# TensorE products rolled into a hardware loop with per-evacuation semaphores, plus a re-laid-out tail for one late result

A Trainium2 kernel in Tile, reviewed for correctness before it was run.

## The reference

~~~python
import numpy as np
def setup_inputs():
    batch, n_heads, seq_t, seq_s, channels = 8, 12, 512, 512, 64
    return {
        "x": np.random.randn(batch, n_heads, seq_t, channels).astype(np.float32),
        "y": np.random.randn(batch, n_heads, seq_s, channels).astype(np.float32),
    }
def reference(x: np.ndarray, y: np.ndarray) -> np.ndarray:
    return np.einsum('bhtc,bhsc->bhts', x, y).astype(np.float32)
import numpy as _np_drawn
_drawn = setup_inputs
def setup_inputs():
    _np_drawn.random.seed(105514959)
    return _drawn()
~~~

## The kernel before

This version passed the check below.

~~~python
from contextlib import ExitStack
import concourse.bass as bass
import concourse.tile as tile
from concourse import bass_utils, mybir
from concourse._compat import with_exitstack
@with_exitstack
def kernel_body(
    ctx: ExitStack,
    tc: tile.TileContext,
    x: bass.AP,
    y: bass.AP,
    out: bass.AP,
):
    nc = tc.nc
    B, H, T, C = x.shape
    _, _, S, _ = y.shape
    P = 128
    G = 16
    Q = P // G
    R = T // Q
    NG = B * H // G
    NH = 2 * NG
    V = G // 4
    K = 8
    E = R // K
    D = 32
    SLOTS = 5
    SPLIT = 36
    W = S // 2
    fp32 = mybir.dt.float32
    bf16 = mybir.dt.bfloat16
    u32 = mybir.dt.uint32
    COPY = mybir.ActivationFunctionType.Copy
    assert C == 2 * D and S == T and R == 2 * D and Q * V == D
    xv = x.rearrange("b h t c -> (b h t c)").rearrange("(g p n) -> g p n", p=P, n=R * C)
    yv = y.rearrange("b h t c -> (b h t c)").rearrange("(g p n) -> g p n", p=P, n=R * C)
    ov = out.rearrange("b h t s -> (b h t s)").rearrange(
        "(o u h q n) -> o h q u n", u=2, h=V, q=Q * E, n=K * S
    )
    sb = ctx.enter_context(tc.tile_pool(name="sb", bufs=1))
    ps = ctx.enter_context(tc.tile_pool(name="ps", bufs=1, space=bass.MemoryType.PSUM))
    slots = [sb.tile([P, K * S], fp32, name=f"slot{i}") for i in range(SLOTS)]
    xks = [sb.tile([P, R, C], bf16, name=f"xk{i}") for i in range(NG - 1)]
    ybs = [[sb.tile([P, R // 2 * D], u32, name=f"yb{h}{i}") for i in range(NG - 1 + h)] for h in range(2)]
    xbs = [sb.tile([P, K * E * D], u32, name=f"xb{half}") for half in range(2)]
    xTs = [sb.tile([P, K * D * E], u32, name=f"xT{i}") for i in range(2)]
    yTs = [sb.tile([P, D * R // 2], u32, name=f"yT{i}") for i in range(2)]
    pms = [ps.tile([P, 4, S], fp32, name=f"pm{i}") for i in range(2)]
    engines = {"act": nc.scalar, "dve": nc.vector, "pool": nc.gpsimd, "pe": nc.tensor, "sp": nc.sync}
    sems, ticks, known, snaps, writer, readers = {}, {}, {e: {} for e in engines}, {}, {}, {}
    def need(name, points):
        best = {}
        for p, v in points:
            if known[name].get(p, 0) < v:
                best[p] = max(best.get(p, 0), v)
        for p, v in list(best.items()):
            if any(snaps[q, w].get(p, 0) >= v for q, w in best.items() if q != p):
                del best[p]
        for p, v in best.items():
            engines[name].wait_ge(sems[p], v)
            known[name][p] = v
            for q, w in snaps[p, v].items():
                known[name][q] = max(known[name].get(q, 0), w)
    def emit(name, make, reads=(), writes=(), dma=None):
        points = [writer[r] for r in (*reads, *writes) if r in writer]
        points += [v for w in writes for v in readers.get(w, ())]
        if name == "pool" and name in ticks:
            points.append((name, ticks[name]))
        need(name, points)
        p, step = (name, 1) if dma is None else (f"dma{dma}", 16)
        if p not in sems:
            sems[p] = tc.alloc_semaphore(p)
        make().then_inc(sems[p], step)
        at = (p, ticks.get(p, 0) + step)
        ticks[p] = at[1]
        snaps[at] = {**known[name], p: at[1]}
        if dma is None:
            snaps[at][name] = at[1]
        for r in reads:
            readers.setdefault(r, []).append(at)
        for w in writes:
            writer[w], readers[w] = at, []
    made_slots, loaded, later, late = [], {}, [], (V * NH - V - 1, V * NH - 1)
    in_front = ["dve", "pool", "dve", "act"]
    def copy(name, dst, src, reads, writes):
        emit(
            name,
            lambda: nc.scalar.activation(dst, src, COPY)
            if name == "act"
            else engines[name].tensor_copy(dst, src),
            reads,
            writes,
        )
    def both(i):
        return [("slot", i, 0), ("slot", i, 1)]
    def slot():
        made_slots.append(len(made_slots) % SLOTS)
        return made_slots[-1]
    def load(n):
        i = loaded[n] = slot()
        emit(
            "sp",
            lambda: nc.sync.dma_start(slots[i], (yv if n % 2 else xv)[n // 2]),
            writes=both(i),
            dma=i,
        )
    def compress(n):
        i = loaded.pop(n)
        g = n // 2
        if n % 2 == 0:
            xk = g % (NG - 1)
            dst = xks[xk].rearrange("p r c -> p (r c)")
            copy("act", dst, slots[i], both(i), [("xk", xk)])
            return
        ys = slots[i].rearrange("p (r c) -> p r c", c=C)
        for half in range(2):
            b = g % (NG - 1 + half)
            yv2 = ybs[half][b].bitcast(bf16).rearrange("p (j c w) -> p j w c", j=R // 2, w=2)
            for ch in range(2):
                copy(
                    in_front[2 * half + ch],
                    yv2[ch * 64:(ch + 1) * 64],
                    ys[half * 64:(half + 1) * 64, :, ch * D:(ch + 1) * D].rearrange(
                        "p (j w) c -> p j w c", w=2
                    ),
                    both(i),
                    [("yb", half, b, ch)],
                )
    def mix(i, name, part):
        g, half = divmod(i, 2)
        ch, u = divmod(part, 2)
        lo = half * 64 + u * D
        xk = g % (NG - 1)
        xv2 = xbs[half].bitcast(bf16).rearrange("p (k e c u) -> p k e c u", k=K, e=E, u=2)
        copy(
            name,
            xv2[part * D:(part + 1) * D, :, :, :, u],
            xks[xk][lo:lo + D, :, ch * D:(ch + 1) * D].rearrange("p (e k) c -> p k e c", k=K),
            [("xk", xk)],
            [("xb", half, part)],
        )
    def transposes(i):
        g, half = divmod(i, 2)
        b = g % (NG - 1 + half)
        emit(
            "dve",
            lambda: nc.vector.transpose(
                xTs[half].rearrange("p (k r e) -> p k e r", k=K, e=E),
                xbs[half].rearrange("p (k e c) -> p k e c", k=K, e=E),
            ),
            [("xb", half, part) for part in range(4)],
            [("xT", half)],
        )
        emit(
            "dve",
            lambda: nc.vector.transpose(
                yTs[half].rearrange("p (r j) -> p j r", r=D),
                ybs[half][b].rearrange("p (j c) -> p j c", c=D),
            ),
            [("yb", half, b, ch) for ch in range(2)],
            [("yT", half)],
        )
    def products(o, k):
        i, h = divmod(o, V)
        xT = xTs[i % 2].bitcast(bf16).rearrange("p (k h m) -> p k h m", k=K, h=V)
        yT = yTs[i % 2].bitcast(bf16)
        n = lambda j: min(S, size(o) - (k + j) * S)
        for j in range(4):
            last = nc.tensor.matmul(
                pms[k // 4][:, j, :n(j)], xT[:, k + j, h, :], yT[:, h * S:h * S + n(j)],
                start=True, stop=True,
            )
        return last
    def corner(o):
        i, h = divmod(o, V)
        xT = xTs[i % 2].bitcast(bf16).rearrange("p (k h m) -> p k h m", k=K, h=V)
        yT = yTs[i % 2].bitcast(bf16)
        kept = xks[1].bitcast(fp32).rearrange("p r c -> p (r c)")[:G, :]
        def make():
            for j in range(P // G):
                last = nc.tensor.matmul(
                    pms[0][:G, j // 2, j % 2 * W:(j % 2 + 1) * W],
                    xT[:, K - 1, h, j * G:(j + 1) * G],
                    yT[:, (h + 1) * S - W:(h + 1) * S],
                    start=True, stop=True,
                )
            return last
        emit("pe", make, [("xT", i % 2), ("yT", i % 2)], [("pm", 0)])
        copy("act", kept, pms[0].rearrange("p j s -> p (j s)")[:G, :], [("pm", 0)], [("xk", 1)])
        dst = ov[i, h].rearrange("(j a m) u n -> u m a j n", j=P // G, a=4)
        for r in range(4):
            emit(
                "sp",
                lambda: nc.sync.dma_start(
                    dst[r % 2, r // 2][:, :, K * S - W:],
                    kept[r::4].rearrange("p (j w) -> p j w", w=W),
                ),
                reads=[("xk", 1)],
                dma="corner",
            )
    def by_act(o):
        return o % 3 == 2 or o >= V * NH - V
    def size(o):
        return K * S - W if o == SPLIT else K * S
    def store(o, s):
        i, h = divmod(o, V)
        name = "act" if by_act(o) else "sp"
        emit(
            name,
            lambda: engines[name].dma_start(ov[i, h][:, :, :size(o)], slots[s][:, :size(o)]),
            reads=both(s),
            dma=s,
        )
    def result(o, s):
        for k in range(0, K, 4):
            pm = k // 4
            half = o // V % 2
            emit("pe", lambda: products(o, k), [("xT", half), ("yT", half)], [("pm", pm)])
            end = min(4 * S, size(o) - k * S)
            copy(
                "dve" if o in late else "act",
                slots[s][:, k * S:k * S + end],
                pms[pm].rearrange("p j s -> p (j s)")[:, :end],
                [("pm", pm)],
                [("slot", s, pm)],
            )
            if k == 0:
                while later:
                    store(*later.pop())
        if by_act(o):
            later.append((o, s))
        else:
            store(o, s)
        if o == SPLIT:
            corner(o)
    def prepare(i):
        if i < NH:
            transposes(i)
        if i + 1 < NH:
            for part in range(4):
                mix(i + 1, "dve", part)
    with tc.tile_critical():
        for g in range(SLOTS):
            load(g)
    with tc.tile_critical():
        for half, name in enumerate(("dve", "pool")):
            emit(
                name,
                lambda: engines[name].memset(xbs[half], 0.0),
                writes=[("xb", half, part) for part in range(4)],
            )
        front = []
        for n in range(2 * NG):
            if n == 11:
                result(3, slot())
            compress(n)
            mix(n // 4, "pool", n % 4)
            if n == 4:
                transposes(0)
            if n < 5:
                load(n + SLOTS)
            elif n in (6, 8):
                load(n // 2 + 7)
            elif n < 10:
                front.append(slot())
            if n > 7 and n < 11:
                result(n - 8, front[n - 8])
            if n == 9:
                transposes(1)
        prepare(2)
        for o in range(V, V * NH):
            result(o, slot())
            if o % V == V - 1:
                prepare(o // V + 2)
        store(*later.pop())
        need("pool", [("dmacorner", ticks["dmacorner"])])
        for i, name in enumerate(("dve", "pool", "dve", "pe", "act")):
            need(name, [(f"dma{i}", ticks[f"dma{i}"])])
_INS = ['x', 'y']
_OUTS = [((8, 12, 512, 512), 'float32')]
def kernel(**inputs):
    import numpy as _np
    import concourse.bacc as _bacc
    import concourse.tile as _tile
    from concourse import mybir as _mybir
    from concourse.bass_utils import run_bass_kernel_spmd as _run
    nc = _bacc.Bacc("TRN2", target_bir_lowering=False, num_devices=1)
    arrays, args = {}, []
    for name in _INS:
        a = _np.ascontiguousarray(inputs[name])
        if a.dtype.kind in "iu":
            a = a.astype(_np.int64)
        arrays[f"in_{name}_dram"] = a
        args.append(nc.dram_tensor(f"in_{name}_dram", a.shape, _mybir.dt.from_np(a.dtype), kind="ExternalInput").ap())
    for i, (shape, dtype) in enumerate(_OUTS):
        dt = _mybir.dt.from_np(_np.dtype(dtype))
        args.append(nc.dram_tensor(f"out_{i}_dram", shape, dt, kind="ExternalOutput").ap())
    with _tile.TileContext(nc) as tc:
        kernel_body(tc, *args)
    r = _run(nc, [arrays], core_ids=[0])
    got = tuple(r.results[0][f"out_{i}_dram"] for i in range(len(_OUTS)))
    return got[0]
~~~

## The change

The change moves all TensorE work into one six-turn loop of sixteen four-matmul groups. Its waits compare semaphores `ev0`..`ev15` and `tr0`/`tr1` with the loop counter, while ScalarE does every normal evacuation. For result 41, parts of 56 rows (u = 0, from column 1024) are recomputed from a gathered stationary operand `picked` into freed input space (`kept`), several rows to a partition, with their store split over the SP and GpSimd queues. The Python bookkeeping still derives every other wait, and it asserts that the loop's fixed waits cover what TensorE needs.

~~~diff
--- before.py
+++ after.py
@@ -24,10 +24,19 @@
     K = 8
     E = R // K
     D = 32
     SLOTS = 5
-    SPLIT = 36
-    W = S // 2
+    TURNS = NH // 2
+    SPLIT = V * NH - 2 * V + 1
+    LEFT = 6
+    N = (K - LEFT) * S
+    GROUP = 4
+    MANY = 4
+    GROUPS = MANY * LEFT // GROUP
+    BEHIND = {SPLIT: range(GROUPS // 2), SPLIT + 4: range(GROUPS // 2, GROUPS)}
+    FEW = ((0, 4, 3), (5, 8, 4), (16, 24, 4))
+    APART = Q
+    TURN = 4 * V
     fp32 = mybir.dt.float32
     bf16 = mybir.dt.bfloat16
     u32 = mybir.dt.uint32
     COPY = mybir.ActivationFunctionType.Copy
@@ -39,49 +48,68 @@
     )
     sb = ctx.enter_context(tc.tile_pool(name="sb", bufs=1))
     ps = ctx.enter_context(tc.tile_pool(name="ps", bufs=1, space=bass.MemoryType.PSUM))
     slots = [sb.tile([P, K * S], fp32, name=f"slot{i}") for i in range(SLOTS)]
-    xks = [sb.tile([P, R, C], bf16, name=f"xk{i}") for i in range(NG - 1)]
-    ybs = [[sb.tile([P, R // 2 * D], u32, name=f"yb{h}{i}") for i in range(NG - 1 + h)] for h in range(2)]
+    keep = sb.tile([P, (NG - 1) * R * D + (2 * NG - 1) * R // 2 * D], u32, name="keep")
+    xks = [
+        keep[:, i * R * D:(i + 1) * R * D].bitcast(bf16).rearrange("p (r c) -> p r c", c=C)
+        for i in range(NG - 1)
+    ]
+    y_places = [
+        keep[:, (2 * (NG - 1) + i) * R // 2 * D:(2 * (NG - 1) + i + 1) * R // 2 * D]
+        for i in range(2 * NG - 1)
+    ]
+    ybs = [y_places[:NG - 1], y_places[NG - 1:]]
+    spare = sb.tile([P, 2, D], fp32, name="spare")
     xbs = [sb.tile([P, K * E * D], u32, name=f"xb{half}") for half in range(2)]
     xTs = [sb.tile([P, K * D * E], u32, name=f"xT{i}") for i in range(2)]
     yTs = [sb.tile([P, D * R // 2], u32, name=f"yT{i}") for i in range(2)]
     pms = [ps.tile([P, 4, S], fp32, name=f"pm{i}") for i in range(2)]
     engines = {"act": nc.scalar, "dve": nc.vector, "pool": nc.gpsimd, "pe": nc.tensor, "sp": nc.sync}
     sems, ticks, known, snaps, writer, readers = {}, {}, {e: {} for e in engines}, {}, {}, {}
-    def need(name, points):
+    def need(name, points, known_by=None, held=None):
         best = {}
         for p, v in points:
             if known[name].get(p, 0) < v:
                 best[p] = max(best.get(p, 0), v)
         for p, v in list(best.items()):
             if any(snaps[q, w].get(p, 0) >= v for q, w in best.items() if q != p):
                 del best[p]
+        if known_by is not None:
+            assert all(p in dict(known_by) and v <= dict(known_by)[p] for p, v in best.items())
         for p, v in best.items():
-            engines[name].wait_ge(sems[p], v)
+            if held is not None:
+                held.append((p, v))
+            elif known_by is None:
+                engines[name].wait_ge(sems[p], v)
             known[name][p] = v
             for q, w in snaps[p, v].items():
                 known[name][q] = max(known[name].get(q, 0), w)
-    def emit(name, make, reads=(), writes=(), dma=None):
+    lanes = {"act": ("act", *(f"ev{i}" for i in range(TURN))), "dve": ("dve", "tr0", "tr1")}
+    def emit(name, make, reads=(), writes=(), dma=None, lane=None, known_by=None, held=None):
         points = [writer[r] for r in (*reads, *writes) if r in writer]
         points += [v for w in writes for v in readers.get(w, ())]
         if name == "pool" and name in ticks:
             points.append((name, ticks[name]))
-        need(name, points)
-        p, step = (name, 1) if dma is None else (f"dma{dma}", 16)
+        need(name, points, known_by, held)
+        p, step = (lane or name, 1) if dma is None else (f"dma{dma}", 16)
         if p not in sems:
             sems[p] = tc.alloc_semaphore(p)
-        make().then_inc(sems[p], step)
+        if held is not None:
+            held.append(make)
+        elif make is not None:
+            make().then_inc(sems[p], step)
         at = (p, ticks.get(p, 0) + step)
         ticks[p] = at[1]
         snaps[at] = {**known[name], p: at[1]}
         if dma is None:
-            snaps[at][name] = at[1]
+            for q in lanes.get(name, (name,)):
+                snaps[at][q] = ticks.get(q, 0)
         for r in reads:
             readers.setdefault(r, []).append(at)
         for w in writes:
             writer[w], readers[w] = at, []
-    made_slots, loaded, later, late = [], {}, [], (V * NH - V - 1, V * NH - 1)
+    made_slots, loaded, held = [], {}, {}
     in_front = ["dve", "pool", "dve", "act"]
     def copy(name, dst, src, reads, writes):
         emit(
             name,
@@ -158,92 +186,147 @@
                 ybs[half][b].rearrange("p (j c) -> p j c", c=D),
             ),
             [("yb", half, b, ch) for ch in range(2)],
             [("yT", half)],
+            lane=f"tr{half}",
         )
     def products(o, k):
-        i, h = divmod(o, V)
-        xT = xTs[i % 2].bitcast(bf16).rearrange("p (k h m) -> p k h m", k=K, h=V)
-        yT = yTs[i % 2].bitcast(bf16)
-        n = lambda j: min(S, size(o) - (k + j) * S)
-        for j in range(4):
+        half, pm = o // V % 2, k // 4
+        turn, at = divmod(2 * o + pm, TURN)
+        emit("pe", None, [("xT", half), ("yT", half)], [("pm", pm)],
+             known_by=[(f"ev{(at - 2) % TURN}", turn + 1), (f"tr{half}", turn + 1)])
+    def four(j, pm):
+        half, h = divmod(j, V)
+        xT = xTs[half].bitcast(bf16).rearrange("p (k h m) -> p k h m", k=K, h=V)
+        yT = yTs[half].bitcast(bf16)
+        for b in range(4):
             last = nc.tensor.matmul(
-                pms[k // 4][:, j, :n(j)], xT[:, k + j, h, :], yT[:, h * S:h * S + n(j)],
+                pms[pm][:, b, :], xT[:, 4 * pm + b, h, :], yT[:, h * S:(h + 1) * S],
                 start=True, stop=True,
             )
         return last
-    def corner(o):
-        i, h = divmod(o, V)
-        xT = xTs[i % 2].bitcast(bf16).rearrange("p (k h m) -> p k h m", k=K, h=V)
-        yT = yTs[i % 2].bitcast(bf16)
-        kept = xks[1].bitcast(fp32).rearrange("p r c -> p (r c)")[:G, :]
-        def make():
-            for j in range(P // G):
-                last = nc.tensor.matmul(
-                    pms[0][:G, j // 2, j % 2 * W:(j % 2 + 1) * W],
-                    xT[:, K - 1, h, j * G:(j + 1) * G],
-                    yT[:, (h + 1) * S - W:(h + 1) * S],
-                    start=True, stop=True,
-                )
-            return last
-        emit("pe", make, [("xT", i % 2), ("yT", i % 2)], [("pm", 0)])
-        copy("act", kept, pms[0].rearrange("p j s -> p (j s)")[:G, :], [("pm", 0)], [("xk", 1)])
-        dst = ov[i, h].rearrange("(j a m) u n -> u m a j n", j=P // G, a=4)
-        for r in range(4):
+    def all_products():
+        with nc.tensor.Fori(1, TURNS + 1, 1) as t:
+            for j in range(2 * V):
+                if j % V == 0:
+                    nc.tensor.wait_ge(sems[f"tr{j // V}"], t)
+                for pm in range(2):
+                    nc.tensor.wait_ge(sems[f"ev{(2 * j + pm - 2) % TURN}"], t)
+                    four(j, pm).then_inc(sems["pe"], 1)
+                for o in BEHIND:
+                    if o % (2 * V) == j:
+                        with nc.tensor.If(t == o // (2 * V) + 1):
+                            for step in held[o]:
+                                if callable(step):
+                                    step().then_inc(sems["pe"], 1)
+                                else:
+                                    nc.tensor.wait_ge(sems[step[0]], step[1])
+    kept = keep[:, :MANY * LEFT * S].bitcast(fp32)
+    runs = kept.rearrange("p (j n) -> p j n", j=MANY)
+    picked = keep[:, 3 * NG * R // 2 * D:].bitcast(bf16)[:, :MANY * LEFT * 96].rearrange(
+        "p (j k m) -> p j k m", j=MANY, k=LEFT
+    )
+    places = [[("xk", i)] for i in range(NG - 1)]
+    for i in range(0, NG - 1, 2):
+        places.append([("yb", 0, b, ch) for b in (i, i + 1) if b < NG - 1 for ch in range(2)])
+    def pick():
+        half, h = divmod(SPLIT % (2 * V), V)
+        xT = xTs[half].bitcast(bf16).rearrange("p (k h q u) -> p k h q u", k=K, h=V, u=2)
+        under = [("yb", 1, b, ch) for b in range(NG - 3, NG - 1) for ch in range(2)]
+        first = APART
+        for lo, hi, many in FEW:
+            rows = (hi - lo) * many
             emit(
-                "sp",
-                lambda: nc.sync.dma_start(
-                    dst[r % 2, r // 2][:, :, K * S - W:],
-                    kept[r::4].rearrange("p (j w) -> p j w", w=W),
+                "dve",
+                lambda: nc.vector.tensor_copy(
+                    picked[:, :many, :, 4 * lo:4 * hi:4],
+                    xT[:, K - LEFT:, h, first:first + rows, 0].rearrange("p k (j e) -> p j k e", j=many),
                 ),
-                reads=[("xk", 1)],
-                dma="corner",
-            )
-    def by_act(o):
-        return o % 3 == 2 or o >= V * NH - V
-    def size(o):
-        return K * S - W if o == SPLIT else K * S
+                [("xT", half)],
+                [("picked", lo)] + (under if lo == 0 else []),
+            )
+            first += rows
+    def pieces(o):
+        half, h = divmod(SPLIT % (2 * V), V)
+        yT = yTs[half].bitcast(bf16)
+        held[o] = []
+        for g in BEHIND[o]:
+            pm = (g - BEHIND[o][0]) % 2
+            def make(g=g, pm=pm):
+                for b in range(GROUP):
+                    j, k = divmod(g * GROUP + b, LEFT)
+                    last = nc.tensor.matmul(
+                        pms[pm][:96, b, :], picked[:, j, k, :], yT[:, h * S:(h + 1) * S],
+                        start=True, stop=True,
+                    )
+                return last
+            emit("pe", make, [("picked", lo) for lo, _, _ in FEW] + [("yT", half)], [("pm", pm)], held=held[o])
+            copy(
+                "act" if pm else "dve", kept[:96, g * GROUP * S:(g + 1) * GROUP * S],
+                pms[pm].rearrange("p j s -> p (j s)")[:96],
+                [("pm", pm)], places[g],
+            )
+        need("pe", [v for pm in range(2) for v in readers[("pm", pm)]], held=held[o])
+    def send():
+        dst = ov[SPLIT // V, SPLIT % V][:, 0, N:]
+        first = APART
+        for lo, hi, many in FEW:
+            rows = (hi - lo) * many
+            name = "pool" if lo else "sp"
+            emit(
+                name,
+                lambda: engines[name].dma_start(
+                    dst[first:first + rows].rearrange("(j e) n -> e j n", j=many),
+                    runs[4 * lo:4 * hi - 3:4, :many],
+                ),
+                reads=[w for place in places for w in place],
+                dma="side" if lo else "corner",
+            )
+            first += rows
     def store(o, s):
         i, h = divmod(o, V)
-        name = "act" if by_act(o) else "sp"
-        emit(
-            name,
-            lambda: engines[name].dma_start(ov[i, h][:, :, :size(o)], slots[s][:, :size(o)]),
-            reads=both(s),
-            dma=s,
-        )
+        to, src = ov[i, h], slots[s]
+        parts = [(to, src)]
+        if o == SPLIT:
+            parts = [(to[:, 1], src[1::2]), (to[:, 0, :N], src[0::2, :N])]
+            parts += [(to[i:APART:2, 0, N:], src[2 * i:2 * APART:4, N:]) for i in range(2)]
+        for to, src in parts:
+            emit("sp", lambda: nc.sync.dma_start(to, src), reads=both(s), dma=s)
     def result(o, s):
         for k in range(0, K, 4):
             pm = k // 4
-            half = o // V % 2
-            emit("pe", lambda: products(o, k), [("xT", half), ("yT", half)], [("pm", pm)])
-            end = min(4 * S, size(o) - k * S)
-            copy(
-                "dve" if o in late else "act",
-                slots[s][:, k * S:k * S + end],
-                pms[pm].rearrange("p j s -> p (j s)")[:, :end],
+            products(o, k)
+            emit(
+                "act",
+                lambda: nc.scalar.activation(
+                    slots[s][:, k * S:(k + 4) * S], pms[pm].rearrange("p j s -> p (j s)"), COPY
+                ),
                 [("pm", pm)],
                 [("slot", s, pm)],
-            )
-            if k == 0:
-                while later:
-                    store(*later.pop())
-        if by_act(o):
-            later.append((o, s))
-        else:
-            store(o, s)
-        if o == SPLIT:
-            corner(o)
+                lane=f"ev{(2 * o + pm) % TURN}",
+            )
+        store(o, s)
     def prepare(i):
         if i < NH:
             transposes(i)
         if i + 1 < NH:
             for part in range(4):
                 mix(i + 1, "dve", part)
     with tc.tile_critical():
+        for at in (TURN - 2, TURN - 1):
+            sems[f"ev{at}"] = tc.alloc_semaphore(f"ev{at}")
+            ticks[f"ev{at}"] = 1
+            nc.scalar.sem_inc(sems[f"ev{at}"], 1)
         for g in range(SLOTS):
             load(g)
-    with tc.tile_critical():
+        emit(
+            "pool",
+            lambda: nc.gpsimd.dma_start(
+                spare[0:17:4, :, :D // 2], xv[0, 0:5].rearrange("p (a b c) -> p a b c", a=2, c=D)[:, :, 0, :D // 2]
+            ),
+            writes=["spare"],
+            dma="side",
+        )
         for half, name in enumerate(("dve", "pool")):
             emit(
                 name,
                 lambda: engines[name].memset(xbs[half], 0.0),
@@ -269,13 +352,20 @@
                 transposes(1)
         prepare(2)
         for o in range(V, V * NH):
             result(o, slot())
+            if o in BEHIND:
+                pieces(o)
+            if o == max(BEHIND):
+                send()
             if o % V == V - 1:
                 prepare(o // V + 2)
-        store(*later.pop())
-        need("pool", [("dmacorner", ticks["dmacorner"])])
-        for i, name in enumerate(("dve", "pool", "dve", "pe", "act")):
+            if o == SPLIT - V - 1:
+                pick()
+        all_products()
+        need("pool", [("dmaside", ticks["dmaside"])])
+        need("dve", [("dmacorner", ticks["dmacorner"])])
+        for i, name in enumerate(("dve", "dve", "dve", "dve", "act")):
             need(name, [(f"dma{i}", ticks[f"dma{i}"])])
 _INS = ['x', 'y']
 _OUTS = [((8, 12, 512, 512), 'float32')]
 def kernel(**inputs):
~~~

## The check

The check is the build for the chip, then a run in the instruction-level simulator with its race detector on. The run must end, and the outputs must be finite and agree with the reference within bounds. The ways it can end:

A. it passes
B. a data race: two accesses to the same memory (SBUF, PSUM or DRAM) that nothing orders, a PSUM bank conflict among them
C. a semaphore race: a wait that different increments can meet, or an increment or clear that is not ordered with a wait and can change what the wait sees
D. deadlock or hang: instructions wait on each other for ever, whether the build finds the cycle, the simulator stops, or the run times out
E. NaN or inf turns up in an output or on the way
F. wrong values: finite, but they differ from the reference by more than the check allows
G. a read of memory that was never written or still holds another tile's data, or an access out of bounds
H. the build refuses the kernel: no space, an operand or instruction that the hardware rules do not allow, or a check of the builder such as low-precision accumulation
I. the chip stops the program with an error

## The review, before the run

**Loop counts.** Turn `t` waits `ev{(2 * j + pm - 2) % TURN}` >= t, and `tr{j // V}` >= t at j = 0 and j = 4. Each `ev` semaphore gets one increment per turn. `ev14` and `ev15` start at 1 through `sem_inc`, so j = 0 of turn t finds 1 + (t-1). Only the yT transpose carries `lane=f"tr{half}"`, so `tr0` counts one per turn. The `known_by` assertion checks the same numbers while building: `turn + 1` equals t.

**`pe` count.** The model's order is products in order of `o`, three pieces after 41, then three after 45. The loop emits the same: 41 % 8 = 1, 45 % 8 = 5, and both have `o // 8 + 1` = 6, the last turn. Product (42, 0) is tick 88 in both.

**PSUM.** `pms` fills all eight banks. Pieces use pm 0, 1, 0. The held list waits for `ev2` >= 6, then `ev3` >= 6, then the DVE copy of the first piece. It ends with waits on the last DVE and ACT readers, so product 42 needs nothing beyond its loop waits. No bank is written while it is being read.

**Dropped waits.** A store waits only on `ev(2o+1)`, and `ev(2o)` is inferred through `lanes`. PE waits on `tr` and infers the xT transpose on `dve`. Both rest on ScalarE and VectorE finishing in program order. The Trainium skill's PSUM page calls these queues strict FIFO, and the old single counters needed the same property. GpSimd keeps its explicit self-wait.

**Overlays in `keep`.**
- The `xks` fill columns 0–10239 and the y places 10240–21503.
- `kept` is 0–12287: xk 0–4 plus `ybs[0][0]` and `ybs[0][1]`. This matches `places[0..5]` at 2048 columns each.
- The last xk read is `mix(11)` and the last `ybs[0][0]` read is `transposes(10)`. Both are emitted at o = 35, and the writes start after 41 with tracked waits.
- `picked` is 18432–19583, inside `ybs[1][3]` and `ybs[1][4]`. These are exactly `under`, last read by `transposes(9)` at o = 31.
- Columns of `picked` that are never gathered hold old finite y values. Their output rows are not sent, so no NaN or unwritten read arises.

**Operand lifetime.** `pick` runs at o = 36, after `transposes(10)` at 35. Halves 12 and 13 do not exist, so `xTs[0]` and `yTs[0]` keep i = 10 through the pieces after 45.

**Layout of result 41.**
- `FEW` covers 12 + 12 + 32 = 56 rows, q = 8..63.
- The stores take u = 1 whole, u = 0 below column 1024, and q = 0..7 above it. Partition 2q matches `src[2 * i:2 * APART:4]`.
- Row `first + j*(hi-lo) + e` is gathered to column 4(lo+e) of run j, and sent from partition 4(lo+e) of run j.
- Piece column (6j+k)*512 matches `runs`, and block 2+k matches `N` = 1024. Nothing is missing or stored twice.

**DMA semaphores.** Four stores share `dma3`, but the next user (o = 46) waits for the maximum, so no partial sum can pass. `dmaside` is waited only at 48 and `dmacorner` at 16.

**Deadlock.** Every wait refers to something emitted earlier in the model, and each engine's stream follows emission order. The PE loop comes last in the text but is its own stream.

**Space and rules.** SBUF takes 209152 bytes per partition against about 212992 usable. SBUF slices with a partition step occur only in DMAs, as with the old `kept[r::4]`. Compute operands step one partition. GpSimd never touches PSUM. Its DMAs are fp32 to fp32.

**Numerics.** The operands are the same bf16 values, with the same single matmul per output.

**Least trust.** `nc.tensor.Fori` and `nc.tensor.If(t == ...)` inside `tile_critical`, with `wait_ge(sems[...], t)` on a loop value, depend on builder support that the earlier version never used. Next is the inference across lanes, if the race detector wanted a direct semaphore for each write. Neither shows a concrete fault.

Chances: A 70, B 7, C 4, D 4, E 1, F 4, G 2, H 7, I 1.

Forecast: A

## The result

The version passed the check. It also gave the right result on a Trainium2 chip.

## An earlier try

An earlier version of this change read memory that it had not written, or went out of bounds:

~~~text
RuntimeError: Attempt to read data for sbuf tensor warm_88 (id: 33) accessed memory that's uninitialized
~~~

From that version to this one:

~~~diff
--- before.py
+++ after.py
@@ -25,8 +25,17 @@
     E = R // K
     D = 32
     SLOTS = 5
-    SPLIT = 36
-    W = S // 2
+    TURNS = NH // 2
+    SPLIT = V * NH - 2 * V + 1
+    LEFT = 6
+    N = (K - LEFT) * S
+    GROUP = 4
+    MANY = 4
+    GROUPS = MANY * LEFT // GROUP
+    BEHIND = {SPLIT: range(GROUPS // 2), SPLIT + 4: range(GROUPS // 2, GROUPS)}
+    FEW = ((0, 4, 3), (5, 8, 4), (16, 24, 4))
+    APART = Q
+    TURN = 4 * V
     fp32 = mybir.dt.float32
     bf16 = mybir.dt.bfloat16
     u32 = mybir.dt.uint32
@@ -40,16 +49,24 @@
     sb = ctx.enter_context(tc.tile_pool(name="sb", bufs=1))
     ps = ctx.enter_context(tc.tile_pool(name="ps", bufs=1, space=bass.MemoryType.PSUM))
     slots = [sb.tile([P, K * S], fp32, name=f"slot{i}") for i in range(SLOTS)]
-    xks = [sb.tile([P, R, C], bf16, name=f"xk{i}") for i in range(NG - 1)]
-    ybs = [[sb.tile([P, R // 2 * D], u32, name=f"yb{h}{i}") for i in range(NG - 1 + h)] for h in range(2)]
+    keep = sb.tile([P, (NG - 1) * R * D + (2 * NG - 1) * R // 2 * D], u32, name="keep")
+    xks = [
+        keep[:, i * R * D:(i + 1) * R * D].bitcast(bf16).rearrange("p (r c) -> p r c", c=C)
+        for i in range(NG - 1)
+    ]
+    y_places = [
+        keep[:, (2 * (NG - 1) + i) * R // 2 * D:(2 * (NG - 1) + i + 1) * R // 2 * D]
+        for i in range(2 * NG - 1)
+    ]
+    ybs = [y_places[:NG - 1], y_places[NG - 1:]]
+    spare = sb.tile([P, 2, D], fp32, name="spare")
     xbs = [sb.tile([P, K * E * D], u32, name=f"xb{half}") for half in range(2)]
     xTs = [sb.tile([P, K * D * E], u32, name=f"xT{i}") for i in range(2)]
     yTs = [sb.tile([P, D * R // 2], u32, name=f"yT{i}") for i in range(2)]
-    warm = sb.tile([P, 2], fp32, name="warm")
     pms = [ps.tile([P, 4, S], fp32, name=f"pm{i}") for i in range(2)]
     engines = {"act": nc.scalar, "dve": nc.vector, "pool": nc.gpsimd, "pe": nc.tensor, "sp": nc.sync}
     sems, ticks, known, snaps, writer, readers = {}, {}, {e: {} for e in engines}, {}, {}, {}
-    def need(name, points):
+    def need(name, points, known_by=None, held=None):
         best = {}
         for p, v in points:
             if known[name].get(p, 0) < v:
@@ -57,31 +74,41 @@
         for p, v in list(best.items()):
             if any(snaps[q, w].get(p, 0) >= v for q, w in best.items() if q != p):
                 del best[p]
+        if known_by is not None:
+            assert all(p in dict(known_by) and v <= dict(known_by)[p] for p, v in best.items())
         for p, v in best.items():
-            engines[name].wait_ge(sems[p], v)
+            if held is not None:
+                held.append((p, v))
+            elif known_by is None:
+                engines[name].wait_ge(sems[p], v)
             known[name][p] = v
             for q, w in snaps[p, v].items():
                 known[name][q] = max(known[name].get(q, 0), w)
-    def emit(name, make, reads=(), writes=(), dma=None):
+    lanes = {"act": ("act", *(f"ev{i}" for i in range(TURN))), "dve": ("dve", "tr0", "tr1")}
+    def emit(name, make, reads=(), writes=(), dma=None, lane=None, known_by=None, held=None):
         points = [writer[r] for r in (*reads, *writes) if r in writer]
         points += [v for w in writes for v in readers.get(w, ())]
         if name == "pool" and name in ticks:
             points.append((name, ticks[name]))
-        need(name, points)
-        p, step = (name, 1) if dma is None else (f"dma{dma}", 16)
+        need(name, points, known_by, held)
+        p, step = (lane or name, 1) if dma is None else (f"dma{dma}", 16)
         if p not in sems:
             sems[p] = tc.alloc_semaphore(p)
-        make().then_inc(sems[p], step)
+        if held is not None:
+            held.append(make)
+        elif make is not None:
+            make().then_inc(sems[p], step)
         at = (p, ticks.get(p, 0) + step)
         ticks[p] = at[1]
         snaps[at] = {**known[name], p: at[1]}
         if dma is None:
-            snaps[at][name] = at[1]
+            for q in lanes.get(name, (name,)):
+                snaps[at][q] = ticks.get(q, 0)
         for r in reads:
             readers.setdefault(r, []).append(at)
         for w in writes:
             writer[w], readers[w] = at, []
-    made_slots, loaded, later, late = [], {}, [], (V * NH - V - 1, V * NH - 1)
+    made_slots, loaded, held = [], {}, {}
     in_front = ["dve", "pool", "dve", "act"]
     def copy(name, dst, src, reads, writes):
         emit(
@@ -160,99 +187,151 @@
             ),
             [("yb", half, b, ch) for ch in range(2)],
             [("yT", half)],
+            lane=f"tr{half}",
         )
     def products(o, k):
-        i, h = divmod(o, V)
-        xT = xTs[i % 2].bitcast(bf16).rearrange("p (k h m) -> p k h m", k=K, h=V)
-        yT = yTs[i % 2].bitcast(bf16)
-        n = lambda j: min(S, size(o) - (k + j) * S)
-        for j in range(4):
+        half, pm = o // V % 2, k // 4
+        turn, at = divmod(2 * o + pm, TURN)
+        emit("pe", None, [("xT", half), ("yT", half)], [("pm", pm)],
+             known_by=[(f"ev{(at - 2) % TURN}", turn + 1), (f"tr{half}", turn + 1)])
+    def four(j, pm):
+        half, h = divmod(j, V)
+        xT = xTs[half].bitcast(bf16).rearrange("p (k h m) -> p k h m", k=K, h=V)
+        yT = yTs[half].bitcast(bf16)
+        for b in range(4):
             last = nc.tensor.matmul(
-                pms[k // 4][:, j, :n(j)], xT[:, k + j, h, :], yT[:, h * S:h * S + n(j)],
+                pms[pm][:, b, :], xT[:, 4 * pm + b, h, :], yT[:, h * S:(h + 1) * S],
                 start=True, stop=True,
             )
         return last
-    def corner(o):
-        i, h = divmod(o, V)
-        xT = xTs[i % 2].bitcast(bf16).rearrange("p (k h m) -> p k h m", k=K, h=V)
-        yT = yTs[i % 2].bitcast(bf16)
-        kept = xks[1].bitcast(fp32).rearrange("p r c -> p (r c)")[:G, :]
-        def make():
-            for j in range(P // G):
-                last = nc.tensor.matmul(
-                    pms[0][:G, j // 2, j % 2 * W:(j % 2 + 1) * W],
-                    xT[:, K - 1, h, j * G:(j + 1) * G],
-                    yT[:, (h + 1) * S - W:(h + 1) * S],
-                    start=True, stop=True,
-                )
-            return last
-        emit("pe", make, [("xT", i % 2), ("yT", i % 2)], [("pm", 0)])
-        copy("act", kept, pms[0].rearrange("p j s -> p (j s)")[:G, :], [("pm", 0)], [("xk", 1)])
-        dst = ov[i, h].rearrange("(j a m) u n -> u m a j n", j=P // G, a=4)
-        for r in range(4):
+    def all_products():
+        with nc.tensor.Fori(1, TURNS + 1, 1) as t:
+            for j in range(2 * V):
+                if j % V == 0:
+                    nc.tensor.wait_ge(sems[f"tr{j // V}"], t)
+                for pm in range(2):
+                    nc.tensor.wait_ge(sems[f"ev{(2 * j + pm - 2) % TURN}"], t)
+                    four(j, pm).then_inc(sems["pe"], 1)
+                for o in BEHIND:
+                    if o % (2 * V) == j:
+                        with nc.tensor.If(t == o // (2 * V) + 1):
+                            for step in held[o]:
+                                if callable(step):
+                                    step().then_inc(sems["pe"], 1)
+                                else:
+                                    nc.tensor.wait_ge(sems[step[0]], step[1])
+    kept = keep[:, :MANY * LEFT * S].bitcast(fp32)
+    runs = kept.rearrange("p (j n) -> p j n", j=MANY)
+    picked = keep[:, 3 * NG * R // 2 * D:].bitcast(bf16)[:, :MANY * LEFT * 96].rearrange(
+        "p (j k m) -> p j k m", j=MANY, k=LEFT
+    )
+    places = [[("xk", i)] for i in range(NG - 1)]
+    for i in range(0, NG - 1, 2):
+        places.append([("yb", 0, b, ch) for b in (i, i + 1) if b < NG - 1 for ch in range(2)])
+    def pick():
+        half, h = divmod(SPLIT % (2 * V), V)
+        xT = xTs[half].bitcast(bf16).rearrange("p (k h q u) -> p k h q u", k=K, h=V, u=2)
+        under = [("yb", 1, b, ch) for b in range(NG - 3, NG - 1) for ch in range(2)]
+        first = APART
+        for lo, hi, many in FEW:
+            rows = (hi - lo) * many
             emit(
-                "sp",
-                lambda: nc.sync.dma_start(
-                    dst[r % 2, r // 2][:, :, K * S - W:],
-                    kept[r::4].rearrange("p (j w) -> p j w", w=W),
+                "dve",
+                lambda: nc.vector.tensor_copy(
+                    picked[:, :many, :, 4 * lo:4 * hi:4],
+                    xT[:, K - LEFT:, h, first:first + rows, 0].rearrange("p k (j e) -> p j k e", j=many),
                 ),
-                reads=[("xk", 1)],
-                dma="corner",
-            )
-    def by_act(o):
-        return o % 3 == 2 or o >= V * NH - V
-    def size(o):
-        return K * S - W if o == SPLIT else K * S
+                [("xT", half)],
+                [("picked", lo)] + (under if lo == 0 else []),
+            )
+            first += rows
+    def pieces(o):
+        half, h = divmod(SPLIT % (2 * V), V)
+        yT = yTs[half].bitcast(bf16)
+        held[o] = []
+        for g in BEHIND[o]:
+            pm = (g - BEHIND[o][0]) % 2
+            def make(g=g, pm=pm):
+                for b in range(GROUP):
+                    j, k = divmod(g * GROUP + b, LEFT)
+                    last = nc.tensor.matmul(
+                        pms[pm][:96, b, :], picked[:, j, k, :], yT[:, h * S:(h + 1) * S],
+                        start=True, stop=True,
+                    )
+                return last
+            emit("pe", make, [("picked", lo) for lo, _, _ in FEW] + [("yT", half)], [("pm", pm)], held=held[o])
+            copy(
+                "act" if pm else "dve", kept[:96, g * GROUP * S:(g + 1) * GROUP * S],
+                pms[pm].rearrange("p j s -> p (j s)")[:96],
+                [("pm", pm)], places[g],
+            )
+        need("pe", [v for pm in range(2) for v in readers[("pm", pm)]], held=held[o])
+    def send():
+        dst = ov[SPLIT // V, SPLIT % V][:, 0, N:]
+        first = APART
+        for lo, hi, many in FEW:
+            rows = (hi - lo) * many
+            name = "pool" if lo else "sp"
+            emit(
+                name,
+                lambda: engines[name].dma_start(
+                    dst[first:first + rows].rearrange("(j e) n -> e j n", j=many),
+                    runs[4 * lo:4 * hi - 3:4, :many],
+                ),
+                reads=[w for place in places for w in place],
+                dma="side" if lo else "corner",
+            )
+            first += rows
     def store(o, s):
         i, h = divmod(o, V)
-        name = "act" if by_act(o) else "sp"
-        emit(
-            name,
-            lambda: engines[name].dma_start(ov[i, h][:, :, :size(o)], slots[s][:, :size(o)]),
-            reads=both(s),
-            dma=s,
-        )
+        to, src = ov[i, h], slots[s]
+        parts = [(to, src)]
+        if o == SPLIT:
+            parts = [(to[:, 1], src[1::2]), (to[:, 0, :N], src[0::2, :N])]
+            parts += [(to[i:APART:2, 0, N:], src[2 * i:2 * APART:4, N:]) for i in range(2)]
+        for to, src in parts:
+            emit("sp", lambda: nc.sync.dma_start(to, src), reads=both(s), dma=s)
     def result(o, s):
         for k in range(0, K, 4):
             pm = k // 4
-            half = o // V % 2
-            emit("pe", lambda: products(o, k), [("xT", half), ("yT", half)], [("pm", pm)])
-            end = min(4 * S, size(o) - k * S)
-            copy(
-                "dve" if o in late else "act",
-                slots[s][:, k * S:k * S + end],
-                pms[pm].rearrange("p j s -> p (j s)")[:, :end],
+            products(o, k)
+            emit(
+                "act",
+                lambda: nc.scalar.activation(
+                    slots[s][:, k * S:(k + 4) * S], pms[pm].rearrange("p j s -> p (j s)"), COPY
+                ),
                 [("pm", pm)],
                 [("slot", s, pm)],
-            )
-            if k == 0:
-                while later:
-                    store(*later.pop())
-        if by_act(o):
-            later.append((o, s))
-        else:
-            store(o, s)
-        if o == SPLIT:
-            corner(o)
+                lane=f"ev{(2 * o + pm) % TURN}",
+            )
+        store(o, s)
     def prepare(i):
         if i < NH:
             transposes(i)
         if i + 1 < NH:
             for part in range(4):
                 mix(i + 1, "dve", part)
-    loaded[0] = slot()
-    nc.sync.dma_start(slots[0], xv[0])
     with tc.tile_critical():
-        for g in range(1, SLOTS):
+        for at in (TURN - 2, TURN - 1):
+            sems[f"ev{at}"] = tc.alloc_semaphore(f"ev{at}")
+            ticks[f"ev{at}"] = 1
+            nc.scalar.sem_inc(sems[f"ev{at}"], 1)
+        for g in range(SLOTS):
             load(g)
+        emit(
+            "pool",
+            lambda: nc.gpsimd.dma_start(
+                spare[0:17:4, :, :D // 2], xv[0, 0:5].rearrange("p (a b c) -> p a b c", a=2, c=D)[:, :, 0, :D // 2]
+            ),
+            writes=["spare"],
+            dma="side",
+        )
         for half, name in enumerate(("dve", "pool")):
             emit(
                 name,
                 lambda: engines[name].memset(xbs[half], 0.0),
                 writes=[("xb", half, part) for part in range(4)],
             )
-        copy("act", warm[:, 1:], warm[:, :1], [], [])
-    with tc.tile_critical():
         front = []
         for n in range(2 * NG):
             if n == 11:
@@ -274,11 +353,18 @@
         prepare(2)
         for o in range(V, V * NH):
             result(o, slot())
+            if o in BEHIND:
+                pieces(o)
+            if o == max(BEHIND):
+                send()
             if o % V == V - 1:
                 prepare(o // V + 2)
-        store(*later.pop())
-        need("pool", [("dmacorner", ticks["dmacorner"])])
-        for i, name in enumerate(("dve", "pool", "dve", "pe", "act")):
+            if o == SPLIT - V - 1:
+                pick()
+        all_products()
+        need("pool", [("dmaside", ticks["dmaside"])])
+        need("dve", [("dmacorner", ticks["dmacorner"])])
+        for i, name in enumerate(("dve", "dve", "dve", "dve", "act")):
             need(name, [(f"dma{i}", ticks[f"dma{i}"])])
 _INS = ['x', 'y']
 _OUTS = [((8, 12, 512, 512), 'float32')]
~~~

## Why

No run shown takes a single part out of this version, so most of this rests on the code, with the passing check and the right chip result as outcome.

**The earlier try.** It stopped on `warm_88`, "accessed memory that's uninitialized". That version had `copy("act", warm[:, 1:], warm[:, :1], [], [])`, and no line in the diff writes `warm` first. This version drops `warm`. Its extra tile `spare` is written by one DMA and never read. That earlier version also had no `Fori`, `picked` or lanes, so its failure says nothing about those.

**Ungathered columns.** `pieces` streams all 96 columns of `picked[:, j, k, :]`. `FEW` fills 15 of them for j = 0..2 and 11 for j = 3, which makes the 56 rows. The others are read too. They are safe because `picked` covers u32 columns 18432–19583 of `keep`, inside `ybs[1][3]` and `ybs[1][4]`, which `compress` filled. A fresh tile for `picked`, if there were space for it, would have met the same kind of refusal as `warm` (not run).

**PSUM reuse in the loop.** Each group issued by `four` waits `ev{(2 * j + pm - 2) % TURN}` >= t, the evacuation of the previous result from the same four banks. ScalarE adds one to each `ev` per turn. Without `nc.scalar.sem_inc(sems[f"ev{at}"], 1)`, turn 1 would wait at j = 0 for `ev14`. Only the evacuation of j = 7 in that turn could raise it, so the loop would hang (not run).

**The build's own check.** `products` runs the full dependency model and asserts that `known_by` covers it. It would reject two slips while building: putting the `tr` lane on the xT transpose, or omitting the last `need("pe", ...)` in `pieces`. In each, a `dve` point would remain outside `known_by` (not run). The assertion does not read the waits typed in `all_products`. Typing `t - 1` for `t` in the `ev` wait there would pass it and let PE overwrite banks still being read (not run).

**The conditional pieces.** Both results 41 and 45 give `o // (2 * V) + 1` = 6. Before result 42, `pe` stands at 80 + 4 + 3 = 87, so product (42, 0) is tick 88, as in the model. Running the pieces in turn 5 would hang (not run): the held list waits for the gathers of `pick`, which come after `transposes(10)`, and for `ev2` >= 6, which is reachable only in turn 6.

**Overlay of `kept`.** Columns 0–12287 cover xk 0–4 and `ybs[0][0]`, `ybs[0][1]`. Their last readers, `transposes(10)` and `mix(11)`, are emitted at o = 35. The evacuations list the same regions in `places[g]`, so `need` sees those readers.

**Shared DMA semaphores.** Result 41 issues four stores on `dma3`. The next writer of slot 3, result 46, waits for the total of all four. The Trainium skill's page on DMA bandwidth and descriptors says a partial count does not identify what has landed. No wait here uses one: `dmaside` is waited on at 48 only.

**Not settled.** The passing runs do not show which waits are necessary or how much timing margin remains. They also do not test the lane inference by itself. A store waits for `ev(2o+1)` and infers `ev(2o)` from ScalarE's order.

## On a chip

The chip run already gave the right result, so what a simulator pass would leave open here is mainly repeatability under other timings, above all the lane inference that a later ScalarE or VectorE completion implies the earlier one. The Trainium skill's page on VectorE perf modes reports stale same-engine reads without a semaphore, but it does not measure the order of two completions seen by another engine. Nothing shown repeats the chip run.

## The review in hindsight

The forecast was right. The deciding steps were the loop counts, "`ev14` and `ev15` start at 1 through `sem_inc`, so j = 0 of turn t finds 1 + (t-1)", and the overlay ranges worked out in columns. The line "Columns of `picked` that are never gathered hold old finite y values" closed the path closest to the earlier try's fault, a read of bytes never written.

One argument is weaker than it sounds: "the old single counters needed the same property". A single counter reaching n needs n increments, so a premature pass needs an instruction later than the awaited one to overtake. With separate lanes, `ev(2o+1)` carries no count of `ev(2o)`. It is enough for the second evacuation to finish before the first. The new scheme therefore leans harder on in-order completion, and the strict-FIFO remark cited speaks of queues. The result does not contradict the conclusion, and the review did list this inference among its doubtful places.

The distrust of `Fori` and `If` was reasonable, as no earlier line used them. The passing build and run closed it.

## What to carry to other kernels

When unrolled waits become a hardware loop, write each semaphore's value at the first and the last turn, and find which increment lets the first turn start. When a build-time assertion checks the waits, compare it with the waits actually issued, because they may be typed twice. When a matmul or copy reads a wider region than was just filled, find an earlier write for every remaining byte: the earlier try stopped on a tile that nothing had written.
